# A change to a kernel

A Trainium2 kernel in raw Bass. Each change is traced through the code before it is run; then its result is given, and at the end why.

## The inputs

From the reference program:

~~~python
D_MODEL = 1024
BATCH = 1
SEQ = 512
DEPTH = 2
DEC_BATCH = 8
DEC_SEQ = 8
PAST_LEN = 256
PAGE_SIZE = 128
N_A = DEPTH // 2
N_B = DEPTH - N_A
CONV_W = 31
N_HEADS = 16
N_KV = 4
GROUP = N_HEADS // N_KV
HEAD_DIM = D_MODEL // N_HEADS
KV_W = N_KV * HEAD_DIM
Q_W = N_HEADS * HEAD_DIM
L_CMP = 32
STRIDE = 16
CMP_R = L_CMP // STRIDE
CMP_HID = 2 * HEAD_DIM
L_SEL = 64
TOP_N = 16
WINDOW = 512
Q_BLK = 128
D_FF = (8 * D_MODEL + 3 * 256 - 1) // (3 * 256) * 256
N_MOD = 6 * DEPTH + 4
EPS = 1e-6
FORCE = 1e3
NEG = -1e30
kernel_name = 'yoco_conformer_nsa_decoder_step'
~~~

The reference program's inputs, by name, type and shape:

~~~text
x_prompt: float32 [1, 512, 1024]
x_sample: float32 [8, 8, 1024]
cache_kv: float32 [20, 128, 4, 4, 64]
page_table: int32 [8, 2]
state_win: float32 [8, 256, 2, 4, 64]
state_conv: float32 [1, 8, 30, 1024]
c_prompt: float32 [1, 1024]
c_sample: float32 [8, 1024]
w_ada: float32 [1024, 16384]
b_ada: float32 [16384]
norm_g: float32 [2, 2, 1024]
conv_w_pw1: float32 [1, 1024, 2048]
conv_b_pw1: float32 [1, 2048]
conv_w_dw: float32 [1, 31, 1024]
conv_b_dw: float32 [1, 1024]
conv_ln_g: float32 [1, 1024]
conv_ln_b: float32 [1, 1024]
conv_w_pw2: float32 [1, 1024, 1024]
ffn_w_up: float32 [2, 1024, 5632]
ffn_w_down: float32 [2, 2816, 1024]
kv_norm_g: float32 [1024]
w_kv: float32 [1024, 1536]
w_cmp1: float32 [2, 32, 64, 128]
w_cmp2: float32 [2, 128, 64]
pe_cmp: float32 [2, 32, 64]
nsa_w_in: float32 [1, 1024, 1072]
nsa_w_o: float32 [1, 1024, 1024]
final_norm_g: float32 [1024]
~~~

## The kernel

This version passes the check below. Parts that the changes do not touch are left out, as marked.

~~~python
from contextlib import ExitStack
import concourse.bass as bass
from concourse import mybir
F32 = mybir.dt.float32
F32R = mybir.dt.float32r
I32 = mybir.dt.int32
ACT = mybir.ActivationFunctionType
ALU = mybir.AluOpType
AX = mybir.AxisListType
P = 128
D = 1024
DC = D // P
# ... lines 13 to 19 left out
NP = FF // P
# ... lines 21 to 24 left out
NH, NKV, G, HD = 16, 4, 4, 64
# ... lines 26 to 35 left out
SLOPES = [2.0 ** (-8.0 * (h + 1) / NH) for h in range(NH)]
# ... lines 37 to 41 left out
UNITS = []
# ... lines 43 to 55 left out
U_FFN = [len(UNITS), 0]
# ... lines 57 to 60 left out
UNITS += [("in", 0, DC, _m * P, P) for _m in range(DC)] + [("in", 0, DC, D, 3 * NH)]
# ... lines 62 to 70 left out
class Pair:
    def __init__(self, s, layer, c_, i, count, nth):
        self.s, self.layer, self.c, self.i = s, layer, c_, i
        self.first, self.last = i == 0, i == count - 1
        self.p = CH0[c_] + CH[c_] - count + i
        self.n = NP * layer + self.p
        self.before = u_down(layer, c_) - 1
        slot = self.before % RING
        first_buf, first_set = (1 if slot < 2 else 0), (1 if slot < 2 else 0)
        self.buf = (first_buf + i) % 2
        self.nth = nth[self.buf]
        nth[self.buf] += 1
        self.a, self.d, self.b = [(0, 1, 2), (4, 5, 3)][(first_set + i) % 2]
        s2, s1, s0 = [2 * ((self.before - back) % RING) for back in (2, 1, 0)]
        self.blocks = [6, s2, s2 + 1, s1, s1 + 1, s0]
        self.freed_at = [self.before - 2, self.before - 1, self.before - 1, self.before, self.before, self.before + 1]
def _pairs():
    out, nth = [], [0, 0]
    for layer in range(2):
        for c_ in range(len(CH)):
            count = CH[c_] - (PLAIN_PAIRS if c_ == 0 else 0)
            for i in range(count):
                out.append(Pair(len(out), layer, c_, i, count, nth))
    return out
PAIRS = _pairs()
def section(layer, c_):
    return [q for q in PAIRS if (q.layer, q.c) == (layer, c_)]
PART_OF_PRODUCT = [1, 1, 2, 3, 4, 5, 6]
PRODUCT_OF_PART = [2, 3, 4, 5, 6, 7]
STRIP = 512
N_STRIP = 16 * D // STRIP
STRIPS_FIRST = 4
ROW_BUF = [0, 1, 2, 3, 4, 5, 6]
ROW_BANK = [0, 1, 2, 0, 1, 2, 2]
ORDER = [0, 2, 1, 3] + list(range(4, 12)) + [24, 25, 26, 27] + list(range(12, 16))
N_EARLY = len(ORDER)
LATE = list(range(16, 24)) + list(range(28, N_STRIP))
assert sorted(ORDER + LATE) == list(range(N_STRIP))
def mod_ready(*which):
    return 4 * (1 + max(ORDER.index(2 * m + e) for m in which for e in range(2)))
STRIPS_AHEAD = 1
STRIP_PLAN = [0, 0, 1, 1] + [1, 1, 1, 1] + [1, 1, 1, 1] + [1, 0] + [1, 0]
STRIPS_TAIL = 1
S_LN, S_PW2 = N_EARLY - 2, N_EARLY - 1
ADA_LATE = 2 * S_LN
# ... lines 116 to 121 stand in the diff
SMP_BACK = [3, 8, 8, 10, 12, 12, 14, 15]
def KVI(n):
    return PROMPTS[n]
# ... lines 125 to 130 left out
    for x_ in range(0, steps, 2):
# ... lines 132 to 135 left out
def _attention_plan():
    plan, items = [], []
    def put(m):
        plan.append(m)
        if m[0] == "prod" and m[2] == len(_blocks(m[1])) - 1:
            items.append(m[1])
            plan.append(("out", m[1], 0))
    for j in range(len(PROMPTS) + 1):
# ... lines 144 to 158 left out
        while n_old < len(old) or n_smp < len(smp):
            if n_smp < len(smp) and (n_smp * max(len(old), 1) < n_old * len(smp) * (2 if j == SMP_BACK[-1] else 1) or n_old == len(old)):
                rest.append(smp[n_smp])
                n_smp += 1
            else:
                rest.append(old[n_old])
# ... lines 165 to 168 left out
            put(m)
    return plan, items
def _with_late_strips(plan):
    todo = []
    for l in range(len(LATE)):
        if l:
            todo.append([("q_turn", l - 1, 0)])
        todo += [[("q_piece", l, 0), ("q_piece", l, 1)]] if l else [[("q_piece", l, 0)], [("q_piece", l, 1)]]
        todo += [[("q_piece", l, k)] for k in range(2, 8)]
        todo[-1].append(("q_row", l, 0))
    todo.append([("q_turn", len(LATE) - 1, 0)])
    out = []
    for m in plan:
        if m[0] == "prod" and todo:
            out += todo.pop(0)
        out.append(m)
    return out + [m for ms in todo for m in ms]
# ... lines 186 to 188 left out
SLOT = {m: k for k, m in enumerate(m for m in ATT if m[0] in ("score", "cmp", "s_score"))}
TURN = {m: k for k, m in enumerate(m for m in ATT if m[0] in TURNS)}
PBUF = {m: k % 4 for k, m in enumerate(m for m in ATT if m[0] == "turn")}
PROD = {m: k for k, m in enumerate(m for m in ATT if m[0] == "prod")}
assert ITEMS == list(range(len(PROMPTS)))
assert TURN[("s_gates", 0, 0)] % 2 == 0 and TURN[("p_gates", 0, 0)] % 2 == 1
def freed(m):
    same = [k for k in PBUF if TURN[k] < TURN[m] and PBUF[k] == PBUF[m]]
# ... lines 197 to 202 left out
def build(nc, a, o, c):
    ctx = ExitStack()
    with ctx:
        sems = {}
        def S(name):
            if name not in sems:
                sems[name] = ctx.enter_context(nc.semaphore(name))
            return sems[name]
        base = [(nc.sbuf_base + 31) // 32 * 32]
        def at(name, shape, off, dt=F32):
            return nc.alloc_sbuf_tensor_at(name, shape, dt, offset=off)
# ... lines 214 to 254 left out
        rR = region(16896)
        raw = at("raw", [P, RING + 1, DC, P], rR)
        PTs = at("PTs", [P, 7, P], rR)
        Ps = at("Ps", [P, 2, 2, NKS], rR + 5632)
# ... lines 259 to 262 left out
        at_6 = [rW + 3 * DC * P * 4, rW + 16384 + 3 * DC * P * 4, rR + 3 * DC * P * 4,
# ... lines 264 to 273 left out
        rA = region(RING_ADA * 4 * STRIP * 4)
        ada = at("ada", [P, RING_ADA, 4, STRIP], rA)
        rX = rA + RING_ADA * 4 * STRIP * 4 - half_k
        assert 2 * 4 * STRIP * 4 + rA <= rX
        Th = [at(f"Th{i}", [P, 4, HT], tF + i * half_k, F32R) for i in range(3)]
        Tl = [at(f"Tl{i}", [P, 4, HT], off_, F32R) for i, off_ in enumerate((tF + 4 * half_k, tF + 3 * half_k, rX))]
        Tf = [at(f"Tf{i}", [P, 4, HT], off_) for i, off_ in enumerate((tF + 4 * half_k, tF + 3 * half_k, rX))]
# ... lines 281 to 284 left out
        Cb.append(at("C2", [P, 2 * NKV, 2, HD], rR + 3 * DC * P * 4))
# ... lines 286 to 291 left out
        gates = at("gates", [P, 4, NH, 3], o3)
# ... lines 293 to 296 left out
        assert o3 + 1312 <= rA + RING_ADA * 4 * STRIP * 4
# ... lines 298 to 300 left out
        expd = at("expd", [3 * NH, 3, P], rH + 34816)
        PT = [at(f"PT{i}", [P, G * P], off_) for i, off_ in enumerate((o2, o2 + 2048, rH + 34816, rW + 30720))]
# ... lines 303 to 308 left out
        Cs = [at(f"Cs{i}", [P, 2, 512], off_) for i, off_ in enumerate((rW + 10240, rW + 18432, rR + 10752))]
        Cw = [at(f"Cw{i}", [P, 2, 512], off_) for i, off_ in enumerate((rW + 14336, rW + 22528, rT))]
# ... lines 311 to 315 left out
        Z = [at(f"Z{i}", [P, 4, HT], off_) for i, off_ in enumerate((rT, rR2))]
# ... lines 317 to 322 left out
        rG = region(2 * D * 4)
        stage = at("stage", [P, 2, D], rG)
        yrows = at("yrows", [P, 3, D], rF)
# ... lines 326 to 332 stand in the diff
        ident = place("ident", [P, P])
        ones = place("ones", [P, P])
# ... lines 335 to 337 left out
        badaT = at("badaT", [P, P], rB)
        w2t = at("w2t", [P, 2, HD], rB)
        cpad = place("cpad", [P, DC, 32])
# ... lines 341 to 353 left out
        slk = place("slk", [P, NH])
# ... lines 355 to 357 left out
        badaL = place("badaL", [P, 4 * len(LATE)])
        assert base[0] <= nc.sbuf_usable_end, (base[0], nc.sbuf_usable_end)
        ps = ctx.enter_context(nc.psum_tensor("ps", [P, 8, 512], F32))
# ... lines 361 to 381 left out
        hi_ready, lo_ready = S("hi_ready"), S("lo_ready")
        tile_done, tile_free = S("tile_done"), S("tile_free")
        ada_in = [S(f"ada_in{i}") for i in range(3)]
# ... lines 385 to 390 stand in the diff
             "down0": a["ffn_w_down"][0], "down1": a["ffn_w_down"][1]}
        wada = a["w_ada"].rearrange("(c p) n -> p c n", p=P)
        def load_unit(sp, u):
            name, r0, K, c0, w = UNITS[u]
            slot = u % RING
            src = W[name][r0:r0 + K * P, :].rearrange("(c p) n -> p c n", p=P)
            sp.dma_start(raw[:, slot, 0:K, 0:w], src[:, :, c0:c0 + w]).then_inc(raw_in[slot], 16)
        def load_pair(sp, q):
# ... lines 399 to 404 stand in the diff
            if n < ADA_LATE:
                eng.wait_ge(ada_in[n % RING_ADA], 16 * (n // RING_ADA + 1))
            else:
                eng.wait_ge(ada_in[ada_at(n)], 16 * (ADA_LATE // RING_ADA + (n - ADA_LATE) // 2 + 1))
        def load_ada(sp, n):
            if n >= RING_ADA:
                sp.wait_ge(ada_used, n - RING_ADA + 1 if n < ADA_LATE + 2 else n - 1)
            c0, k0 = ORDER[n // 2] * STRIP, n % 2 * 4
            landed = ada_in[ada_at(n)]
            sp.dma_start(ada[:, ada_at(n)], wada[:, k0:k0 + 4, c0:c0 + STRIP]).then_inc(landed, 16)
# ... lines 415 to 445 left out
        def _(sp):
            sp.dma_start(ident[:], c["ident"]).then_inc(S("id_in"), 16)
            n_ada = 0
            def strips(n):
                nonlocal n_ada
                while n_ada < min(n, 2 * N_EARLY):
                    load_ada(sp, n_ada)
                    n_ada += 1
            u_next = 0
            def unit():
                nonlocal u_next
                if u_next >= RING:
                    sp.wait_ge(lo_ready, u_next - RING + 1)
                load_unit(sp, u_next)
                u_next += 1
            strips(4)
            unit()
            unit()
            strips(8)
            unit()
            strips(9)
            unit()
            strips(11)
            unit()
            strips(12)
            unit()
            strips(2 * (STRIPS_FIRST + STRIPS_AHEAD) + RING_ADA)
            for u in range(2, U_PW2):
                if u < U_PW2 - 1:
                    unit()
                strips(n_ada + 2 * STRIP_PLAN[u])
            assert n_ada == 2 * S_LN + 1
            assert u_next == U_PW2 + RING
            strips(2 * (S_PW2 + 1))
            def plain(to):
                nonlocal u_next
                while u_next < to:
                    sp.wait_ge(lo_ready, u_next - RING + 1)
                    load_unit(sp, u_next)
                    u_next += 1
            for layer in range(2):
                if layer:
                    plain(U_WO)
                    def sample_rows(b):
                        if b < 2:
                            sp.wait_ge(tile_done, U_WO)
                        elif b == 2:
                            sp.wait_ge(S("gs_dve"), 2)
                            sp.wait_ge(S("pt_pe"), TURN[("p_gates", 0, 0)] + 1)
                        else:
                            sp.wait_ge(S("pt_pe"), TURN[("s_prod", b - 3, 0)] + 1)
                        for pg in range(NPG):
                            page = sp.value_load(pgt[0:1, b * NPG + pg:b * NPG + pg + 1], min_val=0,
                                                 max_val=a["cache_kv"].shape[0] - 1)
                            n = PG // 2
                            sp.dma_start(Cs[b % 3][pg * n:(pg + 1) * n],
                                         page_rows[bass.ds(page, 1), :, :, 512:1024].rearrange("n q e f -> (n q) e f"))\
# ... lines 503 to 524 stand in the diff
                for c_ in range(len(CH)):
                    for q in section(layer, c_):
                        if q.i == 0:
                            sp.wait_ge(lo_ready, q.before)
                        elif q.i == 1:
                            sp.wait_ge(lo_ready, q.before + 1)
                        else:
                            sp.wait_ge(S("part_lo"), 6 * (q.s - 1))
                            sp.wait_ge(S("part_sum"), 4 * (q.s - 1))
                        load_pair(sp, q)
                    for u in range(u_down(layer, c_), u_down(layer, c_) + RING):
                        buf = u % RING // 2
                        gone = [q for q in section(layer, c_) if q.buf == buf][-1].s
                        sp.wait_ge(S("part_lo"), 6 * (gone + 1))
                        sp.wait_ge(S("part_sum"), 4 * (gone + 1))
                        plain(u + 1)
                    plain(u_down(layer, c_) + DC)
            plain(NU)
            for tb in range(5):
                n = P if tb < 4 else TS
                sp.wait_ge(S("fe_act"), tb + 1)
                if tb >= 2:
                    sp.wait_ge(S("fe_dve"), tb - 1)
                dst = o["y_prompt"][0, tb * P:(tb + 1) * P, :] if tb < 4 else o["y_sample"].rearrange("b t d -> (b t) d")
                sp.dma_start(dst, final_rows(tb, n)).then_inc(S(f"y_out{tb % 2}"), 16)
            sp.wait_ge(S("y_out0"), 48)
            sp.wait_ge(S("y_out1"), 32)
        @block.gpsimd
        def _(pool):
# ... lines 554 to 567 left out
            nc.gpsimd.memset(ones[:], 1.0).then_inc(S("const"), 1)
            nc.gpsimd.memset(epst[:], EPS).then_inc(S("const"), 1)
            nc.gpsimd.memset(cpad[:], 0.0).then_inc(S("const"), 1)
            nc.gpsimd.memset(u_p[:, :, 0:CW - 1], 0.0).then_inc(S("const"), 1)
# ... lines 572 to 584 left out
            pool.wait_ge(ada_used, 2 * STRIPS_FIRST - 1)
# ... lines 586 to 614 left out
            nc.gpsimd.memset(up8[96:P, :, TP + 4 * STEPS - 8:], 0.0).then_inc(S("const"), 1)
            pool.wait_ge(S("const"), 5)
# ... lines 617 to 628 left out
            pool.wait_ge(S("const"), 5)
            add_chunk(DC - 4)
            pool.wait_ge(S("cr_ev"), 2)
            pool.dma_start(o["conv_prompt"][0, 0], stage[0:CW - 1, 0, :]).then_inc(S("cr_out"), 16)
            for t in range(NT):
                pool.dma_start(o["conv_sample"][0, :, CW - 1 - NT + t, :], stage[NB * t:NB * t + NB, 1, :]).then_inc(S("cr_out"), 16)
            def constants():
                pool.wait_ge(ada_ev, 4 * N_EARLY)
                pool.wait_ge(S("const"), 7)
                pool.dma_start(w2t[:], a["w_cmp2"].rearrange("t e d -> e t d")).then_inc(S("cb_in"), 16)
                pool.dma_start(distc[:], c["distc"]).then_inc(S("cb_in"), 16)
                pool.dma_start(maskc[:], c["maskc"]).then_inc(S("cb_in"), 16)
                pool.dma_start(tmask[:], c["tmask"]).then_inc(S("cb_in"), 16)
                pool.dma_start(tabc[:], c["tabc"]).then_inc(S("cb_in"), 16)
                for h in range(NH):
                    if h:
                        pool.wait_ge(S("const"), 7 + 2 * h)
                    nc.gpsimd.memset(qsc[64 * (h % 2):64 * (h % 2) + 64, h // 2:h // 2 + 1], -SCALE / SLOPES[h]).then_inc(S("const"), 1)
                    pool.wait_ge(S("const"), 7 + 2 * h + 1)
                    nc.gpsimd.memset(slk[:, h:h + 1], SLOPES[h]).then_inc(S("const"), 1)
            def pages(b):
                if b >= 3:
                    pool.wait_ge(S("ct_pe"), b - 2)
                for pg in range(NPG):
                    page = pool.value_load(pgt[0:1, b * NPG + pg:b * NPG + pg + 1], min_val=0,
# ... lines 654 to 659 left out
            def through(n):
                if n == 0:
                    pool.dma_start(o["conv_sample"][0, :, 0:CW - 1 - NT, :],
                                   a["state_conv"][0, :, NT:CW - 1, :]).then_inc(S("thru"), 16)
                else:
                    pool.dma_start(wss[n - 1, 0:PAST, :],
                                   a["state_win"][n - 1].rearrange("s t h d -> s (t h d)")).then_inc(S("thru"), 16)
            pool.wait_ge(S("cr_out"), 16 * (1 + NT))
            for at_, first, n in ((0, LATE[0], 8), (8, LATE[8], 4)):
                nc.gpsimd.tensor_copy(badaL[:, 4 * at_:4 * (at_ + n)], badaT[:, 4 * first:4 * (first + n)]).then_inc(S("const"), 1)
            n_thru = 0
            for c_ in range(len(CH)):
                for q in section(0, c_):
                    pool.wait_ge(S("part_sum"), 4 * (q.s + 1))
                    if c_ >= 2 and n_thru < 1 + NB:
# ... lines 675 to 682 left out
            pool.wait_ge(S("product"), 7 * len([q for q in PAIRS if q.layer == 0]))
# ... lines 684 to 738 left out
        def _(act):
            A = nc.scalar.activation
            def split_hi(u):
# ... lines 742 to 745 left out
                if u >= RING:
                    act.wait_ge(tile_done, u - RING + 1)
# ... lines 748 to 754 stand in the diff
                    act.wait_ge(tile_done, q.freed_at[k])
                else:
                    act.wait_ge(S("product"), 7 * (q.s - 1) + PRODUCT_OF_PART[k])
                b = q.blocks[k]
                if k == 0:
                    A(bh[:, b:b + 2].rearrange("p b c n -> p (b c) n"), raw[:, 2 * q.buf], ACT.Copy).then_inc(S("part_hi"), 1)
                else:
                    src = raw[:, 2 * q.buf + 1, 4:8] if k == 5 else Sf[:, k - 1]
# ... lines 763 to 774 left out
            def strip_out(s_, turned):
                if s_ is not None:
                    act.wait_ge(ada_used, 2 * s_ + 2)
                    if s_ >= 4:
                        act.wait_ge(ada_tr, s_ - 3)
                    A(row_of(s_), strip_bank(s_), ACT.Copy).then_inc(ada_row, 1)
                if turned is not None:
                    act.wait_ge(ada_tr, turned + 1)
                    for k in range(4):
                        q = 4 * ORDER[turned] + k
                        A(mods[:, q, :], ps[:, 7, 32 * k:32 * k + 9], ACT.Identity, bias=badaT[:, q:q + 1]).then_inc(ada_ev, 1)
# ... lines 786 to 811 left out
            def whole_half(g, h, cc):
                dst = Tf[1][:, cc - 4, 0:TP - HT] if h else Tf[cc // 4 * 2][:, cc % 4, :]
                n = HT if h == 0 else TP - HT
                if h == 0 and cc == 4:
                    act.wait_ge(ada_used, ADA_LATE)
# ... lines 817 to 885 left out
            act.wait_ge(S("const"), 4)
            A(cpad[:, :, 0:1 + NB], ps[:, 6, 0:72].rearrange("p (b k) -> p k b", k=DC), ACT.Copy).then_inc(S("c_act"), 1)
# ... lines 888 to 958 left out
            for j in range(DC):
                for k in range(2):
# ... lines 961 to 982 left out
                    if STRIP_PLAN[u]:
                        strip_out(s_, s_ - 1)
# ... lines 985 to 991 left out
            act.wait_ge(S("const"), 5)
# ... lines 993 to 1005 left out
            strip_out(s_, s_ - 1)
# ... lines 1007 to 1012 left out
            def ln_squares(h, c0, c1):
                for cc in range(c0, c1):
# ... lines 1015 to 1036 left out
            strip_out(S_LN, s_ - 1)
            for m in range(DC - 2):
                split_hi(U_PW2 + m + SPLIT_AHEAD)
                square(0, m)
                if m == 0:
                    strip_out(None, S_LN)
# ... lines 1043 to 1045 left out
            def act_pair(q):
                z, done, last = Z[q.n % 2], S("product"), q.last
                follow = None if last else PAIRS[q.s + 1]
                u = q.before + 1
                def taken(k, bank, at_):
                    act.wait_ge(done, 7 * q.s + k)
                    A(z[:, at_], ps[:, bank, 0:HT], ACT.Copy).then_inc(S("z_copy"), 1)
                act.wait_ge(S("ff_lo"), q.n if q.first else q.n - 1)
                if q.n % NP == PLAIN_PAIRS:
                    act.wait_ge(S("t_lo"), 4 * q.layer + 4)
                taken(1, q.a, 0)
                if not q.first:
                    act_high(PAIRS[q.s - 1])
                part_hi(q, 5)
                if follow:
                    part_hi(follow, 0)
                taken(3, q.b, 3)
                if follow:
                    part_hi(follow, 1)
                taken(4, q.a, 1)
# ... lines 1066 to 1083 left out
            def ffn(layer):
                g = 2 * layer
                act.wait_ge(S("n_lo"), 17 * (1 if layer == 0 else 3))
                u0, q0, first = U_FFN[layer], NP * layer, section(layer, 0)[0]
# ... lines 1088 to 1101 left out
                if layer == 0:
                    strip_out(S_PW2, None)
                inner_hi(layer, 1)
                silu(1)
                part_hi(first, 0)
                inner_hi(layer, 3)
                high(1)
                part_hi(first, 1)
                part_hi(first, 2)
                silu(2)
                inner_hi(layer, 2)
                part_hi(first, 3)
                part_hi(first, 4)
                high(2)
                if layer == 0:
                    strip_out(None, S_PW2)
# ... lines 1118 to 1168 left out
            def rows_out(k):
# ... lines 1170 to 1177 left out
                dst = stage[0:n, tb % 2, 512 * g3:512 * g3 + 512] if g3 < 2 else winst[0:n, tb % 2, :]
                A(dst, src, ACT.Copy).then_inc(S("rt_ev"), 1)
                if g3:
                    A(vrow[0:n, tb, g3 - 1].rearrange("p h d -> p (h d)"), src[:, 256:512], ACT.Copy).then_inc(S("rt_ev"), 1)
            norm3_hi()
            act.wait_ge(S("const"), 7 + 2 * NH)
            for t in range(DC):
                u = U_IN + t
                if u + SPLIT_AHEAD < U_WO:
                    split_hi(u + SPLIT_AHEAD)
                act.wait_ge(tile_done, u + 1)
# ... lines 1189 to 1193 left out
            A(t2[0:3 * NH, 0, :], t2[0:3 * NH, 0, :], ACT.Sigmoid).then_inc(S("q_act"), 1)
# ... lines 1195 to 1202 left out
            def evacuate(m):
# ... lines 1204 to 1207 left out
                if what == "turn":
                    if freed(m):
                        act.wait_ge(S("pv"), freed(m))
                    K = NCP if x_ == 0 else P
# ... lines 1212 to 1233 left out
            for at_, m in enumerate(ATT):
# ... lines 1235 to 1256 left out
                elif what == "q_row":
                    act.wait_ge(ada_used, 2 * N_EARLY + DC * (n + 1))
                    if n:
                        act.wait_ge(ada_tr, N_EARLY + n)
# ... lines 1261 to 1280 left out
        def _(dve):
# ... lines 1282 to 1440 left out
            def add_squares(c0, c1):
                V.tensor_tensor(sqb[:, c0, :], sqb[:, c0, :], sqb[:, c1, :], ALU.add).then_inc(S("st_a0"), 1)
            for cc in (0, 4):
# ... lines 1444 to 1449 left out
                if cc == 0:
# ... lines 1451 to 1453 left out
                    V.tensor_copy(badaT[:], ps[:, 7, 384:512]).then_inc(S("vec_dve"), 1)
# ... lines 1455 to 1506 left out
            dve.wait_ge(S("const"), 4)
# ... lines 1508 to 1534 left out
            for j in range(DC - 3):
# ... lines 1536 to 1552 left out
                def tap_loop(k0, k1):
                    with dve.Fori(0, (k1 - k0) // per) as i:
                        for k in range(k0, k0 + per):
# ... lines 1556 to 1559 left out
                cuts = [0] + [at_ for (j_, at_) in sorted(GLU_AT) if j_ == j and at_] + [7]
                for c0, c1 in zip(cuts, cuts[1:]):
                    if c0:
                        gated(j, c0)
                    tap_loop(3 + c0 * per, 3 + c1 * per)
# ... lines 1565 to 1600 left out
            def part_lo(q, k):
                dve.wait_ge(S("part_hi"), 6 * q.s + k + 1)
                b = q.blocks[k]
                if k == 0:
                    V.tensor_tensor(bl[:, b:b + 2].rearrange("p b c n -> p (b c) n"), raw[:, 2 * q.buf],
                                    bh[:, b:b + 2].rearrange("p b c n -> p (b c) n").bitcast(F32), ALU.subtract).then_inc(S("part_lo"), 1)
                else:
                    src = raw[:, 2 * q.buf + 1, 4:8] if k == 5 else Sf[:, k - 1]
                    V.tensor_tensor(bl[:, b], src, bh[:, b].bitcast(F32), ALU.subtract).then_inc(S("part_lo"), 1)
# ... lines 1610 to 1616 stand in the diff
                    V.tensor_tensor(Sf[:, 0], up[:, 0:4], up[:, 4:8], ALU.add).then_inc(done, 1)
                elif k == 2:
                    dve.wait_ge(done, 4 * q.s + 1)
# ... lines 1620 to 1661 left out
            def dve_pair(q):
                z, done, u = Z[q.n % 2], S("product"), q.before + 1
                follow = None if q.last else PAIRS[q.s + 1]
                if not q.first:
                    pair_tail(PAIRS[q.s - 1])
# ... lines 1667 to 1669 left out
                if not q.first:
                    pair_low(PAIRS[q.s - 1])
# ... lines 1672 to 1698 left out
            def ffn(layer):
                u0, first = U_FFN[layer], section(layer, 0)[0]
# ... lines 1701 to 1763 left out
            dve.wait_ge(ada_ev, 4 * S_LN)
# ... lines 1765 to 1832 left out
            V.tensor_copy(halves(t2[0:3 * NH, 0, :]), tile(u, 3 * NH)).then_inc(tile_free, 1)
# ... lines 1834 to 1907 left out
            def evacuate(m):
# ... lines 1909 to 1912 left out
                if what == "turn":
                    if freed(m):
                        dve.wait_ge(S("pv"), freed(m))
                    K = NCP if x_ == 0 else P
# ... lines 1917 to 1937 left out
                elif what == "s_oturn":
                    q = src[0:HD, 0:P].rearrange("p (c r t) -> p c r t", c=DC, r=2)
                    V.tensor_copy(oTs[0:HD, :, NT * n:NT * n + NT], q[:, :, 0])
                    V.tensor_copy(oTs[HD:P, :, NT * n:NT * n + NT], q[:, :, 1]).then_inc(S("pt_dve"), 1)
            dve.wait_ge(S("cb_in"), 16 * 5)
            dve.wait_ge(S("const"), 7 + 2 * NH)
            dve.wait_ge(S("kc_dve"), 7)
            for at_, m in enumerate(ATT):
                what, n, x_ = m
                if what == "score":
                    scores(n, x_)
# ... lines 1949 to 1962 left out
                elif what == "q_turn":
                    q = 4 * LATE[n]
                    dve.wait_ge(ada_tr, N_EARLY + n + 1)
                    V.tensor_tensor(mods[:, q:q + 4, :], ps[:, 7, P:2 * P].rearrange("p (k b) -> p k b", k=4)[:, :, 0:1 + NB],
                                    badaL[:, 4 * n:4 * n + 4].unsqueeze(2).to_broadcast([P, 4, 1 + NB]), ALU.add).then_inc(ada_ev, 4)
                elif m in TURN and TURN[m] % 2 == 0:
                    evacuate(m)
                if at_ == SPLIT_WO:
                    dve.wait_ge(S("os_hi"), 1)
                    V.tensor_tensor(Ol[:, :, TP:T], oTs[:], Oh[:, :, TP:T].bitcast(F32), ALU.subtract).then_inc(S("os_lo"), 1)
                if at_ in WO_AT:
                    for m_ in WO_AT[at_]:
                        split_lo(U_WO + m_)
            dve.wait_ge(ada_ev, 4 * N_STRIP)
# ... lines 1977 to 1989 left out
        def _(pe):
            M = nc.tensor.matmul
            def tr(out, in_):
                return nc.tensor.transpose(out, in_, ident[0:in_.shape[0], 0:in_.shape[0]])
            def dense(u, hi, lo, ready=None, tiles=1, midway=None, ahead=None):
# ... lines 1995 to 1998 left out
                for k in range(K):
# ... lines 2000 to 2005 left out
                    for v in range(u, u + tiles):
                        s = v % RING
                        for i, (wt, rt) in enumerate(((wh, hi), (wh, lo), (wl, hi))):
                            for h in range(2):
                                last = M(ps[0:w, 2 * s + h, 0:HT], wt[:, s, k, 0:w], rt[:, k, h * HT:(h + 1) * HT],
# ... lines 2011 to 2013 left out
            def strip_half(s_, hf):
# ... lines 2015 to 2025 left out
                last.then_inc(ada_used, 1)
            def strip(s_):
                strip_half(s_, 0)
                strip_half(s_, 1)
            convs = 0
            def turn_strip(s_):
                pe.wait_ge(ada_row, s_ + 1)
                if convs:
                    pe.wait_ge(S("cs_ev"), convs)
                if s_:
                    pe.wait_ge(ada_ev, 4 * s_)
                tr(ps[:, 7, 0:P], row_of(s_)).then_inc(ada_tr, 1)
# ... lines 2038 to 2041 left out
            def stat_half(g, h):
# ... lines 2043 to 2045 left out
                M(statsh(h), ones[:], half(t2[:, (DC - 1) % 2], h), start=False, stop=True).then_inc(S("st_ck"), 1)
# ... lines 2047 to 2052 left out
            def last_pair(g, hi, lo):
                u0 = end_unit(g)
                K = UNITS[u0][2]
# ... lines 2056 to 2096 left out
            def block_in(bk):
                n = xi_rows[bk]
                pe.wait_ge(S(f"xi_in{ROW_BUF[bk]}"), 16)
                if ROW_BANK[bk] in ROW_BANK[:bk]:
                    before = max(k for k in range(bk) if ROW_BANK[k] == ROW_BANK[bk])
                    if before < 5:
                        pe.wait_ge(S("xi_dve"), before + 1)
                    pe.wait_ge(S("xi_act"), before + 1 if before < 5 else 2 * before - 3)
# ... lines 2105 to 2110 left out
            pe.wait_ge(S("const"), 4)
# ... lines 2112 to 2258 left out
            def banks_back(u, last):
                for q in (PAIRS[last.s - 1], last):
# ... lines 2261 to 2267 left out
            def seven(q):
# ... lines 2269 to 2272 left out
                for j, (blk, right, bank) in enumerate(terms):
                    pe.wait_ge(S("part_lo"), 6 * q.s + PART_OF_PRODUCT[j])
                    if q.first:
                        if j == 0:
                            pe.wait_ge(tile_free, q.before - (q.before % RING > 0))
                        elif j == 2:
                            pe.wait_ge(tile_free, q.before + (q.before % RING == 1))
                    elif q.i == 1:
                        if j == 0:
                            pe.wait_ge(tile_free, q.before + 1)
# ... lines 2283 to 2297 left out
                    if q.first and q.c == 0 and j in (2, 3, 5, 6):
                        pe.wait_ge(S("t_lo"), 4 * q.layer + {2: 1, 3: 2, 5: 4, 6: 3}[j])
                    for k in range(4):
                        if isinstance(right, int):
                            hi, lo = Th[right][:, k], Tl[right][:, k]
                        else:
                            k0, c0 = right
                            hi, lo = Hh[:, k0 + k, c0:c0 + HT], Hl[:, k0 + k, c0:c0 + HT]
                        for i, (wt, rt) in enumerate(((bh, hi), (bh, lo), (bl, hi))):
                            last = M(ps[:, bank, 0:HT], wt[:, blk, k], rt, start=(j in (0, 1, 2, 6) and k == 0 and i == 0),
                                     stop=(k == 3 and i == 2), skip_group_check=(j in (3, 4, 5)))
                    last.then_inc(S("product"), 1)
            def ffn(layer):
                first_three(2 * layer)
                for p in range(RING, 2 * PLAIN_PAIRS):
                    dense(U_FFN[layer] + p, Hh, Hl)
                    if layer == 0 and p == RING:
                        turn_strip(S_PW2)
                for c_ in range(len(CH)):
                    for q in section(layer, c_):
                        seven(q)
                    def ready(cc):
                        pe.wait_ge(S("ff_lo"), NP * layer + CH0[c_] + cc + 1)
                    updated(u_down(layer, c_), ah, al, 1 + 2 * layer if c_ == len(CH) - 1 else None, ready, 1,
                            after=section(layer, c_)[-1])
            ffn(0)
# ... lines 2324 to 2338 left out
            def cmp_hidden(g2):
# ... lines 2340 to 2345 left out
                for t, cp in enumerate((CPk, CPv)):
                    for j in range(LC // 2):
                        last = M(ps[:, 6 + t, 0:n], w1s[t][:, j, :], cp[:, j % 8, 0:rows_, j // 8:j // 8 + NCS],
                                 start=(j == 0), stop=(j == LC // 2 - 1))
                    last.then_inc(S("hs_pe"), 1)
            def cmp_keys(g2):
                n = 4 * NKV * NCS
                pe.wait_ge(S("hc"), 2 if g2 == 0 else 5)
                M(ps[0:HD, 6, 0:n], w2t[:, 0, :], t2[:, 1, 0:n], start=True, stop=True).then_inc(S("kc_pe"), 1)
            def cmp_prompt():
# ... lines 2356 to 2358 left out
                for t in range(2):
                    for j in range(LC // 2):
                        last = M(ps[:, 6 + t, 0:G * NCP], w1s[t][:, j, :],
# ... lines 2362 to 2364 left out
            def cmp_prompt_out():
                pe.wait_ge(S("hc"), 8)
                M(ps[0:HD, 6, 0:G * NCP], w2t[:, 0, :], hps[:, 0, 0:G * NCP], start=True, stop=True).then_inc(S("kc_pe"), 1)
                for h in range(NKV):
                    last = M(ps[0:NCP, 7, h * HD:(h + 1) * HD], hps[:, 1, h * NCP:(h + 1) * NCP], w2t[:, 1, :],
# ... lines 2370 to 2429 left out
            def turn(m):
# ... lines 2431 to 2437 left out
                K = P if br < 2 else NCP
# ... lines 2439 to 2442 left out
            def product(n, x_):
# ... lines 2444 to 2450 left out
                K = P if br < 2 else NCP
                for par in range(2):
                    last = M(ps[64 * par:64 * par + 64, 6, 0:2 * P], v,
# ... lines 2454 to 2466 left out
            def s_scores(b):
# ... lines 2468 to 2474 left out
                for br in range(2):
                    for kv in range(NKV):
                        b64, o32 = 64 * (kv % 2), 32 * kv
                        M(ps[o32:o32 + 32, bank + br, 0:PAST], q[kv],
                          KT[b64:b64 + 64, br, kv // 2].rearrange("p e q -> p (e q)"), start=True, stop=True)
                    for kv in range(NKV):
                        b64, o32 = 64 * (kv % 2), 32 * kv
                        M(ps[o32:o32 + 32, bank + br, PAST:NKS], q[kv], kvT[b64:b64 + 64, 2 * br + kv // 2, TP:T],
                          start=True, stop=True)
                for kv in range(NKV):
                    b64, o32 = 64 * (kv % 2), 32 * kv
                    last = M(ps[o32:o32 + 32, bank, NKS:NKS + NCS], q[kv], kcT_s[b64:b64 + 64, kv // 2, b, :],
                             start=True, stop=True)
                last.then_inc(S("sc_pe"), 1)
            def s_turn(m):
# ... lines 2490 to 2494 left out
                for kb in range(3):
                    K = P if kb < 2 else TS
# ... lines 2497 to 2500 left out
            def s_product(b):
# ... lines 2502 to 2507 left out
                for x_ in range(7):
                    for kv in range(NKV):
# ... lines 2510 to 2517 left out
                        last = M(ps[o32, bank, 384:384 + HD], lhs, rhs, start=(x_ == 0), stop=(x_ == 6))
                last.then_inc(S("pt_pe"), 1)
            def late_piece(l, k):
# ... lines 2521 to 2529 stand in the diff
                b = m[1]
                turned(pe, ("s_prod", b, 0))
# ... lines 2532 to 2537 left out
            for m in ATT:
# ... lines 2539 to 2557 left out
                elif what == "s_gates":
# ... lines 2559 to 2561 left out
                    for br in range(3):
                        last = M(ps[:, bank, TS * br:TS * br + TS], expd[:, br, :], t2[0:3 * NH, 0, TP:T], start=True, stop=True)
                    last.then_inc(S("pt_pe"), 1)
                elif what == "p_gates":
                    bank = free_turn(m)
                    for i in range(4):
                        last = tr(ps[:, bank, 48 * i:48 * i + 48], t2[0:3 * NH, 0, P * i:P * i + P])
                    last.then_inc(S("pt_pe"), 1)
                elif what == "q_piece":
                    late_piece(n, x_)
                elif what == "q_turn":
                    pe.wait_ge(ada_row, N_EARLY + n + 1)
                    tr(ps[:, 7, P:2 * P], q_row[:]).then_inc(ada_tr, 1)
                elif what == "vc":
# ... lines 2576 to 2579 left out
                    for e_ in range(2):
                        for h in range(NKV):
                            q = NCS * (NKV * (2 * n + e_) + h)
                            last = M(ps[32 * n:32 * n + NCS, bank, e_ * 256 + HD * h:e_ * 256 + HD * h + HD],
# ... lines 2584 to 2662 left out
~~~

## The check

Each version is built for the chip and then run in the instruction-level simulator with its race detector on. The run must end, and the outputs must be finite and agree with the reference within bounds. A version can fail by a data race, a semaphore race, a deadlock, NaN or inf, wrong values, a read of memory that it has not written, or a refusal by the build. The simulator fills memory that was never written with NaN and refuses most reads of bytes that still belong to an earlier tile.

## Change 1, to the kernel above

~~~diff
--- before.py
+++ after.py
@@ -116,6 +116,7 @@
 assert len(STRIP_PLAN) == U_PW2
 assert STRIPS_FIRST + STRIPS_AHEAD + sum(STRIP_PLAN) + STRIPS_TAIL == S_LN
 RING_ADA = 3
+PIECES = 5
 PROMPTS = [(0, 1), (0, 3), (1, 3), (1, 1), (2, 1), (0, 2), (2, 3), (0, 0),
            (3, 3), (1, 0), (1, 2), (2, 0), (2, 2), (3, 1), (3, 2), (3, 0)]
 SMP_FRONT = [2, 6, 7, 9, 10, 11, 12, 13]
@@ -326,7 +327,7 @@
         Sf = at("Sf", [P, 4, 4, P], rG)
         P2 = at("P2", [P, 8, 2 * NKV, TP // 16], rG)
         vc_s = at("vc_s", [P, 2, NKV, HD], rG)
-        q_ada = at("q_ada", [P, RING_ADA, STRIP], rG + 2048)
+        q_ada = [at(f"q_ada{i}", [P, STRIP], off_) for i, off_ in enumerate((rG + 2048, rG + 4096, rG + 6144, rR + 14848, rR + 3584))]
         q_row = at("q_row", [P, P], o3 + 1312)
         assert o3 + 1312 + 512 <= rA + RING_ADA * 4 * STRIP * 4
         taps4 = at("taps4", [P, 2, 4, STEPS, 32], rG)
@@ -385,6 +386,9 @@
         pair_in = [S(f"pair_in{i}") for i in range(2)]
         ada_used, ada_row, ada_tr, ada_ev = S("ada_used"), S("ada_row"), S("ada_tr"), S("ada_ev")
         x_upd = S("x_upd")
+        piece_in = [(ada_in[0], 16 * (ADA_LATE // RING_ADA + 2)), (ada_in[1], 16 * (ADA_LATE // RING_ADA + 2)),
+                    (ada_in[2], 16 * (ADA_LATE // RING_ADA))]
+        piece_in += [(pair_in[i], 32 * (1 + max(q.nth for q in PAIRS if q.layer == 0 and q.buf == i))) for i in range(2)]
         W = {"pw1": a["conv_w_pw1"][0], "pw2": a["conv_w_pw2"][0], "kv": a["w_kv"],
              "in": a["nsa_w_in"][0], "wo": a["nsa_w_o"][0],
              "up0": a["ffn_w_up"][0], "up1": a["ffn_w_up"][1],
@@ -399,6 +403,8 @@
             src = W[f"up{q.layer}"].rearrange("(c p) n -> p c n", p=P)
             for part, c0 in enumerate((q.p * P, FF + q.p * P)):
                 sp.dma_start(raw[:, 2 * q.buf + part], src[:, :, c0:c0 + P]).then_inc(pair_in[q.buf], 16)
+        def pair_landed(q):
+            return 32 * (q.nth + 1) + 16 * len(range(3 + q.buf, DC * len(LATE), PIECES)) * q.layer
         def ada_at(n):
             return n % RING_ADA if n < ADA_LATE else (n - ADA_LATE) % 2
         def wait_ada(eng, n):
@@ -503,22 +509,22 @@
                                 .then_inc(S(f"s_in{b % 3}"), 16)
                         sp.dma_start(Cw[b % 3][:], win_rows[b]).then_inc(S(f"s_in{b % 3}"), 16)
                     def late_piece(n):
-                        if n < RING_ADA:
+                        if n < PIECES:
                             sp.wait_ge(S("kv_out0"), 16 * (5 + NB))
                             sp.wait_ge(S("kv_out1"), 16 * 4)
                         else:
-                            sp.wait_ge(ada_used, 2 * N_EARLY + n - RING_ADA + 1)
+                            sp.wait_ge(ada_used, 2 * N_EARLY + n - PIECES + 1)
                         c0, k0 = LATE[n // DC] * STRIP, n % DC
-                        sp.dma_start(q_ada[:, n % RING_ADA], wada[:, k0, c0:c0 + STRIP]).then_inc(ada_in[n % RING_ADA], 16)
+                        sp.dma_start(q_ada[n % PIECES][:], wada[:, k0, c0:c0 + STRIP]).then_inc(piece_in[n % PIECES][0], 16)
                     for b in range(3):
                         sample_rows(b)
-                    for n in range(RING_ADA):
+                    for n in range(PIECES):
                         late_piece(n)
                     for what, n, x_ in ATT:
                         if what == "s_prod" and n + 3 < NB:
                             sample_rows(n + 3)
-                        elif what == "q_piece" and DC * n + x_ + RING_ADA < DC * len(LATE):
-                            late_piece(DC * n + x_ + RING_ADA)
+                        elif what == "q_piece" and DC * n + x_ + PIECES < DC * len(LATE):
+                            late_piece(DC * n + x_ + PIECES)
                     sp.wait_ge(S("pt_pe"), TURN[("s_prod", NB - 1, 0)] + 1)
                     plain(U_WO + RING)
                 plain(u_down(layer, 0))
@@ -748,7 +754,7 @@
                 A(wh[:, u % RING, 0:K, 0:w], raw[:, u % RING, 0:K, 0:w], ACT.Copy).then_inc(hi_ready, 1)
             def part_hi(q, k):
                 if k in (0, 5):
-                    act.wait_ge(pair_in[q.buf], 32 * (q.nth + 1))
+                    act.wait_ge(pair_in[q.buf], pair_landed(q))
                 else:
                     act.wait_ge(S("part_sum"), 4 * q.s + k)
                 if q.first:
@@ -1610,7 +1616,7 @@
             def part_sum(q, k):
                 gate, up = raw[:, 2 * q.buf], raw[:, 2 * q.buf + 1]
                 done = S("part_sum")
-                dve.wait_ge(pair_in[q.buf], 32 * (q.nth + 1))
+                dve.wait_ge(pair_in[q.buf], pair_landed(q))
                 if q.s:
                     dve.wait_ge(S("part_lo"), 6 * (q.s - 1) + 1 + k)
                 if k == 1:
@@ -2521,9 +2527,10 @@
                 n = DC * l + k
                 if k == 0 and l:
                     pe.wait_ge(ada_ev, 4 * (N_EARLY + l))
-                pe.wait_ge(ada_in[n % RING_ADA], 16 * (ADA_LATE // RING_ADA + (2 if n % RING_ADA < 2 else 0) + n // RING_ADA + 1))
+                landed, before = piece_in[n % PIECES]
+                pe.wait_ge(landed, before + 16 * (n // PIECES + 1))
                 for g in range(4):
-                    last = M(ps[32 * g:32 * g + 32, 7, 0:P], cpad[:, k, :], q_ada[:, n % RING_ADA, g * P:g * P + P],
+                    last = M(ps[32 * g:32 * g + 32, 7, 0:P], cpad[:, k, :], q_ada[n % PIECES][:, g * P:g * P + P],
                              start=(k == 0), stop=(k == DC - 1))
                 last.then_inc(ada_used, 1)
             def s_out_turn(m):
~~~

### Trace

1. The hunks in order.
   - `PIECES = 5` is added, and `RING_ADA` stays 3.
   - `q_ada` becomes five [P, 512] F32 tiles of 2048 bytes, at rG+2048, rG+4096, rG+6144, rR+14848 and rR+3584.
   - `piece_in` pairs each tile with a semaphore (`ada_in[0..2]`, `pair_in[0..1]`) and a prior count.
   - `pair_landed` replaces `32 * (q.nth + 1)`.
   - SP `late_piece` uses five slots, with a prefetch of five and the reuse wait moved to `n - PIECES + 1`.
   - `part_hi` and `part_sum` wait for `pair_landed(q)`.
   - PE `late_piece` waits on `piece_in` and reads `q_ada[n % PIECES]`.

2. Sizes and legality. `RING` is not printed, but `blocks` uses 6 beside `2 * (x % RING)` and `2*s2+1`, and pair buffers 0 and 1 take raw slots 0..3 out of `RING + 1`, so RING = 3. One raw slot is 8 * 128 * 4 = 4096 bytes, so raw slots 0..3 cover rR+0..16384 of a 16896-byte region. Tile 3 ends at 14848 + 2048 = 16896, exactly the region end. No region grows, so there is no space question. The matmul operand is still [P, 128] F32 in SBUF, which is legal.

3. Do the old tiles move? The old `q_ada` at rG+2048 had three rows of 2048 bytes, so tiles 0..2 keep their addresses.

4. Do tiles 3 and 4 hit neighbours in attention? PTs is 7 * 128 * 4 = 3584 bytes, covering 0..3584. Ps begins at 5632. Tile 4 covers 3584..5632 and fits between them. Cs2 starts at 10752 and is 4096 bytes long, so it ends at 14848, where tile 3 starts. C2 and raw slot 3 overlap tile 3. They belong to the earlier cache and pair phases, and the first pieces come after `sample_rows(2)` and the `kv_out` waits. The printed uses show no conflict there, though some users lie in omitted lines.

5. Are the last projection units in raw slots 0 and 1 finished before piece 4 is written? `sample_rows(0)` waits `tile_done >= U_WO` on SP. A finished tile needed both splits of its raw data, so the earlier reads are over. That closes the front edge.

6. Semaphore counts. There are 12 late strips, so 96 pieces. N_EARLY = 20, S_LN = 18 and ADA_LATE = 36, so each `ada_in` receives 12 early loads. Strips n = 36..39 add two each to semaphores 0 and 1. `piece_in` therefore has 16 * 14, 16 * 14 and 16 * 12, which agrees with the old expression. For `pair_in`, the count before the pieces is 32 times the number of layer 0 pairs in that buffer.
   - Piece 3 waits for that count + 16.
   - Piece 93 waits for + 16 * 19, since `range(3, 96, 5)` has 19 members.
   - `range(4, 96, 5)` also has 19, ending at 94.
   - `pair_landed` adds 16 * 19 for layer 1 and 0 for layer 0, which matches.

   Can two DMAs in flight share one semaphore? Piece n+5 is issued only after `ada_used` counts piece n, which PE read after its full count. The Trainium skill's DMA page warns about two in-flight transfers filling one count. Here only one piece per slot is in flight, so the count is sound.

7. Slot reuse among pieces. Piece 5 waits `ada_used >= 2*20 + 1`, so piece 0 has been used. Piece 50 waits for 46 uses, so piece 45 is done. Piece 95 waits for 91, so piece 90 is done. No piece overwrites another piece still being read.

8. What follows on SP? After the loop it runs `sp.wait_ge(S("pt_pe"), TURN[("s_prod", NB - 1, 0)] + 1)` and `plain(U_WO + RING)`. The latter loads three consecutive units, hence raw slots 0, 1 and 2. These are [DC, 128] tiles, so rR+0..12288 is fully written. Tile 4 at 3584..5632 lies in the tail of raw slot 0 and the head of raw slot 1. The question is whether anything ensures that piece 94, the last in tile 4, has been read before those loads.

9. Waits known to SP at that point. The strongest `ada_used` wait is piece 95's: 40 + 91, meaning pieces 0..90 are used. Piece 94 was issued once piece 89 was used. `lo_ready >= u - RING + 1` for u = U_WO concerns old projection units split long before. For the next two units it asks for splits up to U_WO - 1, also in the projection phase. Only the last `s_prod` remains as a possible closer.

10. Where does piece 94 stand in PE order? In `_with_late_strips`, strip 0 gives 8 todo entries. Each later strip gives a turn, one double piece and six single pieces, again 8. That is 96 entries, plus the final turn: 97. For strip 11 the entries are 88 (turn), 89 (pieces 88, 89) and 90..95 (pieces 90..95). One entry precedes each `prod`. The block function is omitted. The full causal count 2i + 3 per item, over i = 0..3 and four heads, gives 4 * (3+5+7+9) = 96 prods, which matches the 97-entry list. Piece 94 therefore precedes prod 94, inside the last item (3, 0), whose three prods are 93..95.

11. Where is the last `s_prod`? `SMP_BACK[-1]` is 15, while j runs to 16. The merge factor of 2 at j = 15 pushes the sample steps forward among the older item's prods. With `len(PROMPTS) + 1` steps, prods lag by one item, so j = 15 carries item 14's prods (86..92) and j = 16 carries item 15's. The last `s_prod` thus comes before prod 88, and before pieces 89 and 94 are read. The lines that build `old` are omitted, but this lag is what the extra step implies. Fewer prods would only push piece 94 later, into the tail.

12. Result at the end. Once piece 90 is used, SP issues piece 95, finds `pt_pe` already satisfied and starts the three raw loads. Piece 94 may still be landing in tile 4, and PE still has to read it. The DMA page states that two DMAs are ordered only by a completion wait, and SP takes none on piece 94. So the wo load and the piece 94 load write the same bytes unordered, and PE reads `q_ada[4]` unordered against the wo load. In the old version the pieces lived only in rG, outside raw, so waiting for PTs and Ps through `s_prod` sufficed.

13. Remaining place: tile 3's last piece, 93, lies above 12288, outside these three slots. Layer 1 pair loads into raw slot 3 wait for `lo_ready` of later units, far after attention. No hang arises either, since the piece waits were loosened.

14. Weighing. The counts and front edge hold. The fault is the refill of raw slots 0 and 1 over tile 4 without a wait for piece 94, which the race detector should meet on any schedule. Wrong values would be secondary. The forecast is a data race; the residual doubt is the omitted placement of the last `s_prod`.

Verdict before the run: it fails with a data race (chance of passing: 12 in 100).

### Result

The version failed with a data race.

~~~text
RaceCondition: Single-core race (core 0)
WRITE(raw_72) without proper synchronization with prior op WRITE(q_ada4_147) that updates pair_in1 to 624, but this WRITE only waited on pair_in1 >= 608. Both are SDMA packets (numbered per (queue, engine) ring, over the whole run, in the order their producers registered them): prior is packets on HWDGE queue of SP (qSPDynamicHW) engines 0,1,2,3,4,5,6,7,8,9,10,11,12,13,14,15 (#280 on engine 0); current is packets on HWDGE queue of SP (qSPDynamicHW) engines 0,1,2,3,4,5,6,7,8,9,10,11,12,13,14,15 (#283 on engine 0): same ring (engine 0), but no packet from #280 up to (not including) #283 carries  [cut]
Prior Instruction I-978 :  SP DMACopy wait:S[ada_used]>=130 out=[dt.float32@q_ada4_147_set:[[512, 128], [1, 512]]] in=[dt.float32@in_w_ada_dram_set+12598784:[[16384, 128], [1, 512]]] queue=qSPDynamicHW mode=Copy oob_is_err=True cce_op=AluOpType.bypass single_packet=False ant_dge_precooked=True  update:S[pair_in1]+=16
Current Instruction I-985 :  SP DMACopy wait:S[lo_ready]>=82 out=[dt.float32@raw_72_set:[[4096, 128], [128, 8], [1, 128]]] in=[dt.float32@in_nsa_w_o_dram_set+128:[[1024, 128], [131072, 8], [1, 128]]] queue=qSPDynamicHW mode=Copy oob_is_err=True cce_op=AluOpType.bypass single_packet=False ant_dge_precooked=True  update:S[raw_in0]+=16
~~~

## Trying a fix

Step 12 found it: the `raw_72` write is U_WO + 1 in raw slot 0, and `q_ada4_147` is piece 94. The wait `ada_used` >= 130 proves only piece 89, `pair_in1` 608. Tile 4 must end there; a later SP wait could block omitted wo splits.

~~~diff
--- before.py
+++ after.py
@@ -118,4 +118,6 @@
 RING_ADA = 3
 PIECES = 5
+def piece_at(n):
+    return n + (1 if n >= DC * len(LATE) - 2 else 0)
 PROMPTS = [(0, 1), (0, 3), (1, 3), (1, 1), (2, 1), (0, 2), (2, 3), (0, 0),
            (3, 3), (1, 0), (1, 2), (2, 0), (2, 2), (3, 1), (3, 2), (3, 0)]
@@ -405,5 +407,5 @@
                 sp.dma_start(raw[:, 2 * q.buf + part], src[:, :, c0:c0 + P]).then_inc(pair_in[q.buf], 16)
         def pair_landed(q):
-            return 32 * (q.nth + 1) + 16 * len(range(3 + q.buf, DC * len(LATE), PIECES)) * q.layer
+            return 32 * (q.nth + 1) + 16 * len(range(3 + q.buf, DC * len(LATE) - 2, PIECES)) * q.layer
         def ada_at(n):
             return n % RING_ADA if n < ADA_LATE else (n - ADA_LATE) % 2
@@ -514,7 +516,8 @@
                             sp.wait_ge(S("kv_out1"), 16 * 4)
                         else:
-                            sp.wait_ge(ada_used, 2 * N_EARLY + n - PIECES + 1)
+                            sp.wait_ge(ada_used, 2 * N_EARLY + piece_at(n) - PIECES + 1)
                         c0, k0 = LATE[n // DC] * STRIP, n % DC
-                        sp.dma_start(q_ada[n % PIECES][:], wada[:, k0, c0:c0 + STRIP]).then_inc(piece_in[n % PIECES][0], 16)
+                        at_ = piece_at(n) % PIECES
+                        sp.dma_start(q_ada[at_][:], wada[:, k0, c0:c0 + STRIP]).then_inc(piece_in[at_][0], 16)
                     for b in range(3):
                         sample_rows(b)
@@ -2525,5 +2528,5 @@
                 last.then_inc(S("pt_pe"), 1)
             def late_piece(l, k):
-                n = DC * l + k
+                n = piece_at(DC * l + k)
                 if k == 0 and l:
                     pe.wait_ge(ada_ev, 4 * (N_EARLY + l))
~~~

Pieces 94 and 95 take turns 95 and 96, so tiles 0 and 1, after `ada_used` reaches 131 and 132. Tile 4 then ends with piece 89, already read before the wo loads. Both tiles reach 20 pieces, matching `n // PIECES + 1`; `pair_landed` counts 19 and 18. The original waited for 133, so no later wait is added. Remaining risk is an omitted user of tile 3 or of the semaphores. Chance of passing: 85 in 100.

The patched version passed the check.

The run passes and bears out the cause: with piece 89 last in tile 4, the refill has nothing left to race. The patched version was not run on a chip. This cures the fault and keeps five tiles; pieces 94 and 95 each wait for one more use. An SP wait for `ada_used` 135 before `plain(U_WO + RING)` could block wo splits; that is a guess at left-out lines, untested.

## Why change 1 failed

Within one ring, a later write is not ordered after an earlier write, and nothing is ordered across engines; a wait on completion, or on a use that follows it, closes the pair. Before the change the late pieces lay in `rG`, outside `raw`, so their final trips needed no wait before the W_o loads.

A chip can be harmed too: either write may land last, and PE's read of piece 94 is not ordered before the W_o load, so the products with `w_ada` or the W_o data could be wrong (not run).

The trace in hindsight. The forecast was right, and steps 8, 9 and 12 decided it. Steps 10 and 11 rested on left-out lines: the 96 prods and the place of the last `s_prod` were inferred, and the runs confirm neither exactly. The report shows only that the last `s_prod` stands before piece 94 in PE order, because SP's `pt_pe` wait on a later one would have covered 624. What matters is settled: nothing SP had waited for before the refill covered 624. The message fits step 6, since 624 - 16*19 = 320, which is ten pairs of 32; the number of layer 0 pairs itself is in left-out lines. Step 2's inferred RING = 3 fits too, because `lo_ready>=82` gives unit 84, and 84 % 3 = 0 is the reported slot. Its `2*s2+1` misquotes the code's `s2 + 1`, where `s2` is already doubled.

To carry over. When a prefetch ring gains a tile inside memory that another buffer reloads later, check that the reload is ordered after the last use of that tile, since reuse waits inside the ring need not cover its final trips.
